# A change to a kernel

A Trainium2 kernel in raw Bass. Each change is traced through the code before it is run; then its result is given, and at the end why.

## The inputs

From the reference program:

~~~python
D_MODEL = 1024
BATCH = 1
SEQ = 256
DEPTH = 2
D_MIX = D_MODEL
CONV_W = D_MIX // 4
CONV_K = 31
POOL_W = D_MIX // 4
POOL_WINDOWS = (2, 4, 8, 16)
POOL_G = 4
POOL_GW = POOL_W // POOL_G
HEAD_DIM = 64
ATTN_W = D_MIX // 2
N_HEADS = ATTN_W // HEAD_DIM
IDX_HEADS = 4
IDX_DIM = 64
TOPK_MAX = 256
Q_BLOCK = 128
ROPE_THETA = 10000.0
PLE_DIM = 256
EPS = 1e-6
SPLITS = (CONV_W, CONV_W, CONV_W,
          POOL_W, POOL_W,
          ATTN_W, ATTN_W, ATTN_W, ATTN_W,
          IDX_HEADS * IDX_DIM, IDX_DIM, IDX_HEADS)
D_IN = 3 * CONV_W + 2 * POOL_W + 4 * ATTN_W + IDX_HEADS * IDX_DIM + IDX_DIM + IDX_HEADS
CTX_LEN = 256
GRID_W = 64
NEG_INF = -1e30
GLA_HEADS = 6
GLA_DK = 32
GLA_DV = 64
GLA_LOWRANK = 16
GLA_TAU = 16.0
GLA_CHUNK = 16
ROPE_BASE = 10000.0
SC_WIDTH = 256
SC_GROUPS = 4
NA_HEADS = 6
NA_DH = 64
NA_WIN_ROWS = 8
NA_WIN_COLS = 16
FFN_DIM = 2816
GLA_QK = GLA_HEADS * GLA_DK
GLA_V = GLA_HEADS * GLA_DV
NA_W = NA_HEADS * NA_DH
_drawn_inputs = setup_inputs
def setup_inputs(seed=0):
    out = dict(first_inputs(seed))
    for name, value in second_inputs(seed + 1).items():
        if name != "x":
            out[name + "_2"] = value
    return out
def setup_inputs(seed=0):
    import zlib
    import numpy as np
    out = dict(_drawn_inputs(seed))
    spreads = {}
    factors = {'conv_dw_b': 4.73,
     'conv_ln_b': 8.0,
     'conv_pw_b': 5.814,
     'pool_b': 6.271,
     'gla_wg2_fw_2': 2.916,
     'gla_bg_fw_2': 8.0,
     'gla_wg2_bw_2': 2.872,
     'gla_bg_bw_2': 8.0,
     'gla_norm_g_2': 6.386,
     'sc_conv_b_2': 8.0,
     'na_rpb_2': 64.0,
     'ffn_conv_b_2': 7.119,
     'norm_ffn_g_2': 2.962}
    for name, (base, spread) in spreads.items():
        noise = np.random.default_rng([zlib.crc32(name.encode()), seed]).standard_normal(out[name].shape)
        drawn = base * np.exp(spread * noise) if base else spread * noise
        out[name] = __import__('jax').numpy.asarray(drawn.astype(out[name].dtype))
    for name, factor in factors.items():
        out[name] = (out[name] * factor).astype(out[name].dtype)
    return out
~~~

## The kernel

This version passes the check below. Parts that the changes do not touch are left out, as marked.

~~~python
from contextlib import ExitStack
import numpy as np
import concourse.bass as bass
from concourse import mybir
F32 = mybir.dt.float32
F32R = mybir.dt.float32r
ALU = mybir.AluOpType
ACT = mybir.ActivationFunctionType
AX_X = mybir.AxisListType.X
P = 128
T = 256
TC = 512
TT = T // P
NTOK = TC // P
D = 1024
KS = D // P
DEPTH = 2
UNIT = 1024
EPS = 1e-6
# ... lines 20 to 49 left out
FT = FFN // P
# ... lines 51 to 59 left out
VW = 384
# ... lines 61 to 81 left out
BESIDE_ROWS = (5, 4)
# ... lines 83 to 98 left out
    def add(ws, unsplit=False):
        widths.extend(ws)
        native.extend([unsplit] * len(ws))
    def rows(units):
        rows_at.extend([len(widths) + AHEAD] * units)
# ... lines 104 to 143 left out
def build(nc, ws, prm, cc, c1, c2, xt, ptin, mat1, wgp, nab, out):
    with ExitStack() as ctx:
        sems = {}
        def S(name):
            if name not in sems:
                sems[name] = ctx.enter_context(nc.semaphore(name))
            return sems[name]
# ... lines 151 to 153 left out
        NHI = sb(ctx, "NHI", [P, KS, TC], F32R)
        NLO = sb(ctx, "NLO", [P, KS, TC], F32R)
# ... lines 156 to 162 left out
        CV2 = sb(ctx, "CV2", [P, KS, 40])
# ... lines 164 to 169 left out
        def prm_col(name, i=0, n=1):
            a = PC[name] + i
            return PRM[:, a:a + n]
# ... lines 173 to 218 left out
        GS = sb(mix, "GS", [P, 4, 24])
# ... lines 220 to 223 left out
        GQ = sb(st, "GQ", [P, 3072])
# ... lines 225 to 238 left out
        SQ2 = sb(st, "SQ2", [P, KS, TC])
# ... lines 240 to 247 left out
        bank = [ctx.enter_context(nc.psum_tensor(f"bank{i}", [P, 512], F32)) for i in range(8)]
# ... lines 249 to 261 left out
        GTA = GQ[:, 1536:3072].rearrange("p (i k) -> p i k", i=4)
# ... lines 263 to 295 left out
        class Side:
            def __init__(self, eng, name):
                self.eng, self.name, self.seen, self.u, self.r, self.tile = eng, name, {}, 0, 0, 0
            def nth(self, name, k=1):
                self.seen[name] = self.seen.get(name, 0) + k
                return self.seen[name]
# ... lines 302 to 307 stand in the diff
        def ends_pair(it, uc=False):
            return it[1] == TT - 1 and it[3] == uc
        SH1, SC1, G1, SH2, SC2, G2 = (KS * i for i in range(6))
        block = ctx.enter_context(nc.Block())
        @block.sync
        def _(sp):
# ... lines 314 to 316 left out
            for u in range(NU):
# ... lines 318 to 321 left out
                if u >= RAW:
# ... lines 323 to 325 left out
                    elif NATIVE[w]:
                        sp.wait_ge(S("unit_done"), w + 1)
# ... lines 328 to 335 left out
        def _(pool):
            me = Side(pool, "pool")
            nc.gpsimd.memset(CV2[:], 0.0).then_inc(S("cv_zeroed"), 1)
# ... lines 339 to 360 left out
            for l in range(DEPTH):
# ... lines 362 to 364 left out
                nt = 4 if l < DEPTH - 1 else 2
# ... lines 366 to 392 left out
        def _(pe):
# ... lines 394 to 398 left out
            def unit():
                u = me.u
                me.u += 1
                k = SPLIT_NO[u]
                pe.wait_ge(S("lo_ready"), k + 1)
                return WHI[:, k % SPL, :], WLO[:, k % SPL, :]
            def rows(b, s0=0, s1=KS, at=0, tiles=1):
                if s0 == 0 and at == 0 and b in held:
                    pe.wait_ge(*held[b])
                for s in range(s0, s1):
                    u = R_AT[me.r]
                    if s % 2 == 0:
                        pe.wait_ge(S(f"raw{u % RAW}"), 16 * (u // RAW + 1))
                    g = 32 * (s % 4)
                    ins = nc.tensor.matmul(bank[b][g:g + 32, :], CV2[:, s, 8 - 2 * at:40 - 2 * at],
                                           RAWB[:, u % RAW, (s % 2) * 512:(s % 2 + 1) * 512],
                                           start=(s < 4 and at == 0), stop=(s >= 4 and at == tiles - 1))
                    if s % 2 == 1:
                        ins.then_inc(S("row_done"), 1)
                        me.r += 1
            def columns(b, tiles=1):
                pe.wait_ge(S("rows_copied"), me.nth("rows_copied"))
                for j in range(4):
                    ins = nc.tensor.matmul(bank[b][:, 2 * tiles * j:2 * tiles * (j + 1)], ROWS[:, j * P:(j + 1) * P],
                                           cst("sel")[:, 0:2 * tiles], start=True, stop=True)
                ins.then_inc(S("cols_ready"), 1)
                read_by(b, "mod_done")
            def fm(slabs, n, rhs, freed, given=None, given_from=0, order=None, b=None):
# ... lines 427 to 431 left out
                for i, s in enumerate(order):
                    if i % 8 == 0:
                        hi, lo = unit()
# ... lines 435 to 437 left out
                    xh, xl = rhs(s)
# ... lines 439 to 445 left out
            def native(b, freed):
# ... lines 447 to 454 left out
                ins.then_inc(S("unit_done"), 1)
                read_by(b, freed)
            def fm_side_by_side(tiles, n, rhs, freed, given, order=range(KS), pause=None, between=None):
# ... lines 458 to 464 left out
                for i, s in enumerate(order):
                    if i == pause:
                        between()
                    pe.wait_ge(S(given), me.nth(given))
                    w = slice(s * P, (s + 1) * P)
                    xh, xl = rhs(s)
                    for b, (hi, lo) in zip(bs, ws_):
# ... lines 472 to 474 left out
                        ins = nc.tensor.matmul(o, lo[:, w], xh, start=False, stop=(i == KS - 1))
                        if i == KS - 1:
                            ins.then_inc(S("unit_done"), 1)
                for b in bs:
                    read_by(b, freed)
# ... lines 480 to 497 stand in the diff
                for b in range(b0, b0 + tts):
                    read_by(b, "v_freed")
# ... lines 500 to 517 stand in the diff
                for u in range(3):
                    units[u] = unit()
                    part(u, units, (2, 3), "c_split", False)
# ... lines 521 to 526 left out
                for u in range(3):
                    part(u, units, (0, 1), "x_split", True)
# ... lines 529 to 535 stand in the diff
            def x_new(s):
                return NHI[:, s, T:TC], NLO[:, s, T:TC]
# ... lines 538 to 541 left out
            def stats_behind(m, n, sq):
# ... lines 543 to 546 left out
                nt, last = n // P, sq.shape[1] - 2
# ... lines 548 to 624 left out
            def spread_scales(given, done, n=TT):
                pe.wait_ge(S(given), me.nth(given))
# ... lines 627 to 631 left out
            for l in range(DEPTH):
                zb = NZ1 * l
                def beside_values1(u):
# ... lines 635 to 639 left out
                    if u == 2 - l:
                        pe.wait_ge(S("ld_cst"), 16)
# ... lines 642 to 649 stand in the diff
                    pe.wait_ge(S("z_freed"), zb + z + k)
# ... lines 651 to 762 left out
                def ple():
                    hi, lo = unit()
                    for j in range(4):
                        b = me.next_tile()
                        if b in held:
                            pe.wait_ge(*held[b])
                        for k in range(2):
                            w = slice((2 * j + k) * P, (2 * j + k + 1) * P)
                            nc.tensor.matmul(bank[b][:, 0:T], hi[:, w], PLEH[:, 0, k, :], start=(k == 0), stop=False)
                            nc.tensor.matmul(bank[b][:, 0:T], hi[:, w], PLEH[:, 1, k, :], start=False, stop=False)
                            ins = nc.tensor.matmul(bank[b][:, 0:T], lo[:, w], PLEH[:, 0, k, :], start=False, stop=(k == 1))
                        ins.then_inc(S("unit_done" if j == 3 else "ple_ready"), 1)
                        read_by(b, "ple_freed")
                for t in range(NZ1):
# ... lines 777 to 782 left out
                    else:
# ... lines 784 to 789 stand in the diff
                    if t == 1:
# ... lines 791 to 830 left out
            for l in range(DEPTH):
                uc = l < DEPTH - 1
# ... lines 833 to 1035 left out
                        ins.then_inc(S("gpv_done"), 1)
                        read_by(O_BANK[pr], "og_read")
# ... lines 1038 to 1047 stand in the diff
                    return nc.tensor.matmul(bk[:, 0:nk], ZB[half(e), Z2["nq"] + pr, o + qt * P:o + (qt + 1) * P],
                                            ZB[half(e), Z2["nk"] + pr, o:TC], start=True, stop=True)
                def pv2(j, it, bk):
                    pr, qt, nk, own = it
                    o, k0 = (T, 2) if own else (0, 0)
                    for kt in range(nk // P):
                        for e in range(2):
                            h = 2 * pr + e
                            ins = nc.tensor.matmul(bk[half(e), o + qt * P:o + (qt + 1) * P],
                                                   V2[:, k0 + kt, VW + h * 64:VW + (h + 1) * 64],
# ... lines 1058 to 1067 stand in the diff
                held[4] = (S("t_ready"), me.nth("t_ready", KS))
                fm_side_by_side(AHEAD, n, rhs, "up_freed", "x_split")
                columns(5)
# ... lines 1071 to 1082 left out
        def _(act):
            me = Side(act, "act")
            split = 0
            def A(out, in_, func=ACT.Copy, **kw):
                return nc.scalar.activation(out, in_, func, **kw)
            def split_to(n):
                nonlocal split
                while split < min(n, NW):
# ... lines 1091 to 1095 left out
                    if k >= SPL:
                        act.wait_ge(S("unit_done"), SPLIT_W[k - SPL] + 1)
                    A(WHI[:, k % SPL, 0:w], RAWB[:, u % RAW, 0:w]).then_inc(S("hi_ready"), 1)
            def rest(n=1):
                for _ in range(n):
                    me.u += 1
                    split_to(me.u + AHEAD)
# ... lines 1103 to 1110 stand in the diff
                        ins = A(NHI[:, s, w], TB2[:, s, w], ACT.Identity, bias=MOD[:, l, shift + s, c:c + 1])
                    ins.then_inc(S("xh_ready"), 1)
# ... lines 1113 to 1120 left out
            def guess(m, g, given):
                act.wait_ge(S(given), me.nth(given))
                A(g, m, ACT.Abs_reciprocal_sqrt).then_inc(S("rs_guess"), 1)
            def squares(n, sq, s, k):
                A(sq[:, k:k + 2, 0:n], X[:, s:s + 2, 0:n], ACT.Square).then_inc(S("sq_ready"), 1)
            summed = [0]
            def residual(n, units, sq):
                ring = sq.shape[1]
                for m in range(KS + 2):
                    if m < KS:
                        rest(units)
                    if m >= 3 and m % 2 == 1 and m < KS:
                        act.wait_ge(S("wo_freed"), me.nth("wo_freed", 2))
                        if m - 3 >= ring:
                            act.wait_ge(S("sq_used"), 2 * summed[0] + (m - 5) // 2)
                        squares(n, sq, m - 3, min(m - 3, ring - 2))
                    if m >= KS:
                        act.wait_ge(S("wo_freed"), me.nth("wo_freed"))
                        if m == KS and m - 2 >= ring:
                            act.wait_ge(S("sq_used"), 2 * summed[0] + (m - 4) // 2)
                        k = min(KS, ring) - 2 + m - KS
                        A(sq[:, k, 0:n], X[:, m - 2, 0:n], ACT.Square).then_inc(S("sq_ready"), 1)
                summed[0] += 1
                me.tile += KS
# ... lines 1145 to 1179 left out
            for l in range(DEPTH):
                if l == 0:
                    for k in range(KS // 2):
                        act.wait_ge(S(f"ld_x{k}"), 16)
                        for s in (2 * k, 2 * k + 1):
# ... lines 1185 to 1207 stand in the diff
                        j = k - 1
# ... lines 1209 to 1213 left out
                    if k < n:
# ... lines 1215 to 1221 left out
                        for e in range(2):
                            A(L1[:, s, e, 0:nk], L1[:, s, e, 0:nk], ACT.Identity, scale=ST1[:, s, 3, e:e + 1]).then_inc(S("p_ready"), 1)
                def beside(t):
                    if t == 1:
                        for qt in range(TT):
                            act.wait_ge(S("wi_ready"), me.nth("wi_ready"))
                            A(WI[:, qt, :], bank[6 + qt][:, 64:64 + IDXH]).then_inc(S("wi_freed"), 1)
                    if l > 0 and t == 0:
                        act.wait_ge(S("ld_ctx"), 16)
                    if l > 0 and 1 <= t <= 4:
                        A(PL[:, 2 * t - 2:2 * t, :], X[:, 2 * t - 2:2 * t, T:TC], ACT.Square).then_inc(S("csq_ready"), 1)
# ... lines 1233 to 1247 left out
                for t in range(UNDIVIDED, NZ1):
# ... lines 1249 to 1253 left out
                    A(Z[:, t, :], bank[t % 4 if t < ATTEND_FROM - 1 else t % 2][:, 0:T], ACT.Identity,
                      bias=prm_col(f"bin{l}", t)).then_inc(S("z_freed"), 1)
# ... lines 1256 to 1289 left out
                    if t == 22:
                        act.wait_ge(S("pw_ready"), me.nth("pw_ready"))
                        act.wait_ge(S("pb_ready"), l + 1)
                        for m in range(2):
                            ins = A(YP[:, m, :], bank[5][:, m * T:(m + 1) * T], ACT.Identity, bias=PB[:, m:m + 1],
                                    scale=prm_col(f"pools{l}", m))
# ... lines 1296 to 1308 left out
                def ple(u):
                    if u == 0:
                        rest()
                    for j in range(4):
                        if j < 3:
                            act.wait_ge(S("ple_ready"), me.nth("ple_ready"))
                        else:
                            act.wait_ge(S("unit_done"), me.u)
# ... lines 1317 to 1328 stand in the diff
                split_hi(T, CT, 0, "y_ready", range(2))
                for m in range(KS):
                    rest()
# ... lines 1332 to 1337 left out
                for m in range(KS + 2):
# ... lines 1339 to 1348 left out
                    if l > 0 and m < KS:
                        act.wait_ge(S("tc_ready"), m + 1)
                        A(NHI[:, m, T:TC], TBC[:, m, :], ACT.Identity, bias=MOD[:, 0, SH1 + m, 1:2]).then_inc(S("xh_ready"), 1)
# ... lines 1352 to 1357 left out
            for l in range(DEPTH):
                uc = l < DEPTH - 1
                n = TC if uc else T
                seqs = 2 if uc else 1
# ... lines 1362 to 1372 stand in the diff
                    A(gate_part(GTA, i), bank[GATE_BANK[i]][:, 0:VW].rearrange("p (t k) -> p t k", t=2),
                      ACT.Abs).then_inc(S("act_chain"), 1)
                def tile(i):
                    unit()
# ... lines 1377 to 1390 left out
                def fold_last_heads():
                    act.wait_ge(S("rope_done"), me.nth("rope_done", 3))
                    A(K45[0:64, :], ZB[64:P, Z2["gqk"], :])
                    A(K45[64:P, :], ZB[64:P, Z2["gqk"], :]).then_inc(S("act_chain"), 1)
                    act.wait_ge(S("act_chain"), me.nth("act_chain"))
                    A(ZB[64:P, Z2["gqk"], :], ZB[0:64, Z2["gqk"], :]).then_inc(S("qk_folded"), 1)
                def cross_exponentials():
# ... lines 1398 to 1407 left out
                    A(EQ0[:], BG[:, :, 0:T], ACT.Exp).then_inc(S("ex_ready"), 1)
                def query_exponentials():
                    act.wait_ge(S("eq_centred"), me.nth("eq_centred"))
                    A(EQ[:, :, 0:n], EQ[:, :, 0:n], ACT.Exp).then_inc(S("ex_ready"), 1)
                def key_exponentials(j):
                    act.wait_ge(S("ek_centred"), me.nth("ek_centred"))
                    a, b = ((0, 320), (320, 672), (672, 1184))[j]
                    A(EK[:, a * 2 * seqs:b * 2 * seqs], EK[:, a * 2 * seqs:b * 2 * seqs], ACT.Exp).then_inc(S("ex_ready"), 1)
                def output_hi(k):
                    act.wait_ge(S("yo_ready"), me.nth("yo_ready"))
                    A(NHI[:, k, 0:n], ZB[:, Z2["r"] + k, 0:n]).then_inc(S("xh_ready"), 1)
                if l == 0:
                    for s in range(KS):
                        if s == 4:
                            rest()
# ... lines 1423 to 1451 stand in the diff
                        for j in range(3):
# ... lines 1453 to 1463 left out
                    if i == 13:
                        act.wait_ge(S("z_freed"), me.nth("z_freed", 13))
                        A(ZB[:, Z2["r"]:Z2["r"] + 3, 0:n], ZB[:, Z2["r"]:Z2["r"] + 3, 0:n], ACT.Silu).then_inc(S("rsilu_ready"), 1)
# ... lines 1467 to 1476 left out
                def end_of_gated(i):
                    if i == 0:
                        guess(GS[:, 0, 0:12 * seqs], GS[:, 2, 0:12 * seqs], "oms_eps")
                    if i == 1:
# ... lines 1481 to 1487 stand in the diff
                    if ends_pair(it, uc):
# ... lines 1489 to 1491 left out
                        A(NHI[:, 5 + k, 0:n], OY[:, k, 0:n]).then_inc(S("xh_ready"), 1)
                if l == 0:
                    act.wait_ge(S("o_freed"), me.nth("o_freed", 2 * DEPTH))
# ... lines 1495 to 1500 stand in the diff
                shift_hi(l, n, SH2)
                act.wait_ge(S("x_split"), me.nth("x_split", KS))
                for p in range(FT + 2):
                    if p < FT:
                        for w in range(2):
# ... lines 1506 to 1509 left out
                            A(CF[:, w, p % 3, 0:n], bank[me.next_tile()][:, 0:n], ACT.Identity,
                              bias=prm_col(f"fb{l}", j), scale=prm_col(f"fw{l}", 2 * FT + j)).then_inc(S("centre_ready"), 1)
                        if uc and up_end(2 * p):
                            copy_rows(up_group(2 * p)[0], up_group(2 * p)[2])
                    if 1 <= p < FT + 1:
                        act.wait_ge(S("up_freed"), me.nth("up_freed", 2))
                        A(CF[:, 0, (p - 1) % 3, 0:n], CF[:, 0, (p - 1) % 3, 0:n], ACT.Silu).then_inc(S("fsilu_ready"), 1)
# ... lines 1517 to 1523 left out
        def _(dve):
# ... lines 1525 to 1537 left out
            def rest(n=1):
                for _ in range(n):
                    me.u += 1
                    split_to(me.u + AHEAD)
            def unit(n=1):
                rest(n)
                dve.wait_ge(S("unit_done"), me.u)
            def rsqrt(m, g, t, out, done="dve_chain"):
                dve.wait_ge(S("rs_guess"), me.nth("rs_guess"))
                for o, last in ((g, "dve_chain"), (out, done)):
                    V.scalar_tensor_tensor(t, m, -0.5, g, ALU.mult, ALU.mult).then_inc(S("dve_chain"), 1)
                    dve.wait_ge(S("dve_chain"), me.nth("dve_chain"))
                    V.tensor_tensor(t, t, g, ALU.mult).then_inc(S("dve_chain"), 1)
                    dve.wait_ge(S("dve_chain"), me.nth("dve_chain"))
                    V.scalar_tensor_tensor(o, t, 1.5, g, ALU.add, ALU.mult).then_inc(S(last), 1)
                    dve.wait_ge(S(last), me.nth(last))
# ... lines 1554 to 1564 left out
            def stats(n):
                nt = n // P
# ... lines 1567 to 1585 left out
            def modulation(b, tiles=1):
                l, first = taken[0] // ROW_TILES, 4 * (taken[0] % ROW_TILES)
                taken[0] += tiles
                dve.wait_ge(S("cols_ready"), me.nth("cols_ready"))
                for i in range(tiles):
                    at = slice(first + 4 * i, first + 4 * i + 4)
                    made = bank[b][:, 0:8 * tiles].rearrange("p (j r c) -> p j r c", j=4, c=2)[:, :, i, :]
                    ins = V.tensor_tensor(MOD[:, l, at, :], made, bl(prm_col(f"bada{l}", at.start, 4), 2), ALU.add)
                ins.then_inc(S("mod_done"), 1)
            taken = [0]
            def softmax(items, bias, lbuf, stb, scale, together, between=None):
                n = len(items)
                for i in range(n + 1):
                    if i < n:
# ... lines 1600 to 1603 left out
                        for e in range(2):
                            V.tensor_tensor_reduce(out=lbuf[:, k, e, 0:nk], in0=bank[(2 * i + e) % 3][:, 0:nk], in1=bias(items[i], e),
                                                   scale=1.0, scalar=-3.0e38, op0=ALU.add, op1=ALU.max,
                                                   accum_out=stb[:, k, 0, e:e + 1]).then_inc(S("s_freed"), 1)
                        dve.wait_ge(S("s_freed"), me.nth("s_freed", 2))
                        V.tensor_scalar(stb[:, k, 1, :], stb[:, k, 0, :], -scale, None, ALU.mult).then_inc(S("l_ready"), 1)
# ... lines 1610 to 1628 left out
            for l in range(DEPTH):
                if l == 0:
                    dve.wait_ge(S("ld_gain"), 16)
                    for k in range(KS // 2):
                        for s in (2 * k, 2 * k + 1):
                            unscaled_lo(l, s)
# ... lines 1635 to 1645 stand in the diff
                    if s < KS:
                        V.scalar_tensor_tensor(Y1[:, s, :], X[:, s, 0:T], prm_col(f"norm{l}", s), MS1[:, 3, :],
# ... lines 1648 to 1655 left out
                if l == 0:
                    dve.wait_ge(S("ld_prm"), 16)
# ... lines 1658 to 1718 left out
                def attend(k):
                    n = len(ITEMS1)
                    if k < n:
# ... lines 1722 to 1725 left out
                        for e in range(2):
                            V.tensor_tensor_reduce(out=L1[:, s, e, 0:nk], in0=bank[2 + e][:, 0:nk], in1=MB[:, qt, 0:nk],
                                                   scale=1.0, scalar=-3.0e38, op0=ALU.add, op1=ALU.max,
# ... lines 1729 to 1800 left out
                def lows(src, slabs, first):
                    for m in slabs:
                        dve.wait_ge(S("xh_ready"), me.nth("xh_ready"))
                        V.tensor_tensor(NLO[:, first + m, 0:T], src[:, m, :], NHI[:, first + m, 0:T].bitcast(F32),
                                        ALU.subtract).then_inc(S("y_split"), 1)
                split_to(me.u + 1 + AHEAD)
                dve.wait_ge(S("cstat_ready"), me.nth("cstat_ready"))
# ... lines 1808 to 1818 stand in the diff
                    gated(CT, (m,), 0, 0)
                lows(CT, range(2), 0)
                if l > 0:
                    V.scalar_tensor_tensor(GM[:], MOD[:, 0, SC1:SC1 + KS, :], 1.0, bl(prm_col("nmix0", 0, KS), 2),
                                           ALU.add, ALU.mult).then_inc(S("dve_chain"), 1)
                    dve.wait_ge(S("dve_chain"), me.nth("dve_chain"))
                    V.tensor_tensor(GF[:], GM[:, :, 0], prm_col("fin1", 0, KS), ALU.mult).then_inc(S("gf_made"), 1)
# ... lines 1826 to 1865 left out
            V.tensor_scalar(GR[:, 0, TT:], sums[:, :, 0], EPS, None, ALU.add).then_inc(S("dve_chain"), 1)
            dve.wait_ge(S("dve_chain"), me.nth("dve_chain"))
            V.scalar_tensor_tensor(GR[:, 0, 0:TT], GR[:, 0, TT:], EPS, sums[:, :, 1], ALU.mult, ALU.add).then_inc(S("ms_eps"), 1)
# ... lines 1869 to 1872 left out
            for s in range(KS + 1):
# ... lines 1874 to 1878 left out
                if s >= 1:
                    dve.wait_ge(S("xh_ready"), me.nth("xh_ready"))
                    dve.wait_ge(S("t_ready"), me.nth("t_ready"))
                    V.scalar_tensor_tensor(NLO[:, s - 1, 0:T], TB2[:, s - 1, 0:T], MOD[:, 0, SH1 + s - 1, 0:1],
                                           NHI[:, s - 1, 0:T].bitcast(F32), ALU.add, ALU.subtract).then_inc(S("x_split"), 1)
# ... lines 1884 to 1894 stand in the diff
                            ins = V.scalar_tensor_tensor(TB2[:, s, w], X[:, s, w], GM[:, s, c:c + 1], bank[4][:, w], ALU.mult, ALU.mult)
                    if s < KS:
                        ins.then_inc(S("t_ready"), 1)
                    if s >= 1:
                        dve.wait_ge(S("xh_ready"), me.nth("xh_ready"))
                        dve.wait_ge(S("t_ready"), me.nth("t_ready"))
                        for c in range(n // T):
                            w = slice(c * T, (c + 1) * T)
# ... lines 1903 to 1911 stand in the diff
                    for c in range(n // T):
                        w = slice(c * T, (c + 1) * T)
                        ins = V.scalar_tensor_tensor(X[:, m, w], b[:, w], MOD[:, l, gate + m, c:c + 1], X[:, m, w],
                                                     ALU.mult, ALU.add)
                    ins.then_inc(S("wo_freed"), 1)
# ... lines 1917 to 1919 left out
            for l in range(DEPTH):
                uc = l < DEPTH - 1
                n = TC if uc else T
                seqs = 2 if uc else 1
                nt = 2 * seqs
                if uc:
# ... lines 1926 to 1933 stand in the diff
                    dve.wait_ge(S("rot_ready"), me.nth("rot_ready"))
# ... lines 1935 to 1940 left out
                def short_conv(k):
# ... lines 1942 to 1945 left out
                    V.tensor_scalar(x, a, w[1], prm_col(f"scbias{l}", k), ALU.mult, ALU.add).then_inc(S("dve_chain"), 1)
# ... lines 1947 to 2047 left out
                def output(k):
                    z = ZB[:, Z2["r"] + k, 0:n]
# ... lines 2050 to 2060 stand in the diff
                    V.tensor_tensor(z, z, bank[O_BANK[k]][:, 0:n], ALU.mult).then_inc(S("yo_ready"), 1)
                def output_lo(k):
                    dve.wait_ge(S("xh_ready"), me.nth("xh_ready"))
                    V.tensor_tensor(NLO[:, k, 0:n], ZB[:, Z2["r"] + k, 0:n], NHI[:, k, 0:n].bitcast(F32),
# ... lines 2065 to 2069 left out
                for u in range(4):
                    rest()
                    if u == 1:
                        dve.wait_ge(S("ld_c2"), 16 * 2 * (l + 1))
                        for t in range(3):
# ... lines 2075 to 2081 stand in the diff
                                                   0.0, gate_part(GTA, k), ALU.min, ALU.subtract).then_inc(S("g_ready"), 1)
# ... lines 2083 to 2104 left out
                for i in range(nt):
                    masks(i)
                for k in range(3):
# ... lines 2108 to 2123 stand in the diff
                def bias2(it, e):
# ... lines 2125 to 2133 left out
                softmax(items2(uc), bias2, L2, ST2, 1.0, False, end_of_gated)
                for k in range(3):
# ... lines 2136 to 2143 stand in the diff
                for p in range(FT + 2):
                    if p == 2:
                        modulation(5)
                    if uc and up_end(2 * p - 4):
# ... lines 2148 to 2363 left out
~~~

## The check

Each version is built for the chip and then run in the instruction-level simulator with its race detector on. The run must end, and the outputs must be finite and agree with the reference within bounds. A version can fail by a data race, a semaphore race, a deadlock, NaN or inf, wrong values, a read of memory that it has not written, or a refusal by the build. The simulator fills memory that was never written with NaN and refuses most reads of bytes that still belong to an earlier tile. The race detector takes semaphore waits and drains, with what follows from them, as order. Queue order serves between TensorE's matmuls and transposes, except in the row-tile case below; on another engine it does not order a compute instruction's write after an earlier compute instruction's read, whatever the distance. It also counts as data races, when nothing orders them, two engines on one PSUM bank and 32-partition quadrant, reads included; two matmuls from different row tiles of one tiling mode into one bank and quadrant; and two Pool instructions in which different Q7 cores both read or both write the same 16 partitions, the cores being counted from each operand's start partition. A wait on an engine's compute instruction covers its earlier compute instructions. Most reads of SBUF or PSUM bytes last written under another tensor's name are refused, padding included.

## Change 1, to the kernel above

~~~diff
--- before.py
+++ after.py
@@ -302,6 +302,8 @@
             def next_tile(self):
                 self.tile += 1
                 return (self.tile - 1) % 4
+            def from_bank_0(self):
+                self.tile += -self.tile % 4
         def items2(uc):
             return [(pr, qt, T if own else TC, own) for pr in range(NAH // 2) for own in ((False, True) if uc else (False,))
                     for qt in range(TT)]
@@ -480,18 +482,22 @@
             def tm(tts, w, given=None, between=None, b0=0):
                 for u in range(4):
                     hi, lo = unit()
-                    for k in range(2):
+                    if given is not None and u == 3:
+                        pe.wait_ge(S(given), me.nth(given, 2))
+                    for i in range(2 * tts):
+                        k, t = (i // tts, i % tts) if u < 3 else (i % 2, i // 2)
                         s, c = 2 * u + k, slice(k * w, (k + 1) * w)
-                        if given is not None:
+                        if given is not None and u < 3 and t == 0:
                             pe.wait_ge(S(given), me.nth(given))
-                        for t in range(tts):
-                            if s == 0 and b0 + t in held:
-                                pe.wait_ge(*held[b0 + t])
-                            o = bank[b0 + t][:, 0:w]
-                            xh, xl = NHI[:, s, t * P:(t + 1) * P], NLO[:, s, t * P:(t + 1) * P]
-                            nc.tensor.matmul(o, xh, hi[:, c], start=(s == 0), stop=False)
-                            nc.tensor.matmul(o, xl, hi[:, c], start=False, stop=False)
-                            ins = nc.tensor.matmul(o, xh, lo[:, c], start=False, stop=(s == 7))
+                        if s == 0 and b0 + t in held:
+                            pe.wait_ge(*held[b0 + t])
+                        o = bank[b0 + t][:, 0:w]
+                        xh, xl = NHI[:, s, t * P:(t + 1) * P], NLO[:, s, t * P:(t + 1) * P]
+                        nc.tensor.matmul(o, xh, hi[:, c], start=(s == 0), stop=False)
+                        nc.tensor.matmul(o, xl, hi[:, c], start=False, stop=False)
+                        ins = nc.tensor.matmul(o, xh, lo[:, c], start=False, stop=(s == 7))
+                        if s == 7 and t < tts - 1:
+                            ins.then_inc(S("v_made"), 1)
                     ins.then_inc(S("unit_done"), 1)
                     if between is not None:
                         between(u)
@@ -500,18 +506,21 @@
             def first_values():
                 def part(u, units, tokens, given, done):
                     hi, lo = units[u]
-                    for k in range(2):
+                    for i in range(4):
+                        k, t = (i // 2, tokens[i % 2]) if u < 3 else (i % 2, tokens[i // 2])
                         s, c = 2 * u + k, slice(k * VW, (k + 1) * VW)
-                        pe.wait_ge(S(given), me.nth(given))
-                        for t in tokens:
-                            b = (t + 2) % 4
-                            if s == 0 and b in held:
-                                pe.wait_ge(*held[b])
-                            o = bank[b][:, 0:VW]
-                            xh, xl = NHI[:, s, t * P:(t + 1) * P], NLO[:, s, t * P:(t + 1) * P]
-                            nc.tensor.matmul(o, xh, hi[:, c], start=(s == 0), stop=False)
-                            nc.tensor.matmul(o, xl, hi[:, c], start=False, stop=False)
-                            ins = nc.tensor.matmul(o, xh, lo[:, c], start=False, stop=(s == 7))
+                        if i in (0, 2) and u < 3 or i < 2 and u == 3:
+                            pe.wait_ge(S(given), me.nth(given))
+                        b = (t + 2) % 4
+                        if s == 0 and b in held:
+                            pe.wait_ge(*held[b])
+                        o = bank[b][:, 0:VW]
+                        xh, xl = NHI[:, s, t * P:(t + 1) * P], NLO[:, s, t * P:(t + 1) * P]
+                        nc.tensor.matmul(o, xh, hi[:, c], start=(s == 0), stop=False)
+                        nc.tensor.matmul(o, xl, hi[:, c], start=False, stop=False)
+                        ins = nc.tensor.matmul(o, xh, lo[:, c], start=False, stop=(s == 7))
+                        if s == 7 and t != 1:
+                            ins.then_inc(S("v_made"), 1)
                     if done:
                         ins.then_inc(S("unit_done"), 1)
                 units = {}
@@ -529,7 +538,7 @@
                 units[3] = unit()
                 part(3, units, (2, 3), "c_split", False)
                 part(3, units, (0, 1), "x_split", True)
-                for b in (2, 3, 0, 1):
+                for b in range(4):
                     read_by(b, "v_freed")
             def x_lat(s):
                 return NHI[:, s, 0:T], NLO[:, s, 0:T]
@@ -642,8 +651,6 @@
                         spread_scales("r_tok", "r_spread")
                         read_by(4, "r_copied")
                 tm(TT, 512, "u_split", beside_values1, b0=6)
-                if l == 0:
-                    pe.wait_ge(S("c_ready"), me.nth("c_ready"))
                 def rotate(g):
                     name, k = ROPES1[g]
                     z, b = Z1[name], 4 + g // 5
@@ -784,6 +791,7 @@
                         native(b, "z_freed")
                     if t in ROWS1:
                         i = ROWS1.index(t)
+                        pe.wait_ge(S("c_ready"), 1)
                         rows(5, 4 * (i % 2), 4 * (i % 2) + 4, i // 2, 2)
                     if t == ROW_GROUP_AT:
                         columns(5, 2)
@@ -1038,10 +1046,11 @@
                 def end_of_gated(i):
                     if i == 0:
                         output_means()
-                    if i == 1:
+                    if i == 2:
                         output_scales()
-                    if i >= 1 and i - 1 < 2 * BESIDE_ROWS[l]:
-                        rows(3, 4 * ((i - 1) % 2), 4 * ((i - 1) % 2) + 4, (i - 1) // 2, BESIDE_ROWS[l])
+                    h = i - (3 if uc else 1)
+                    if 0 <= h < 2 * BESIDE_ROWS[l]:
+                        rows(3, 4 * (h % 2), 4 * (h % 2) + 4, h // 2, BESIDE_ROWS[l])
                 def score2(it, e, bk):
                     pr, qt, nk, own = it
                     o = T if own else 0
@@ -1058,10 +1067,12 @@
                                                    PT2[:, j % 2, e, kt * P:(kt + 1) * P], start=(kt == 0), stop=(kt == nk // P - 1))
                     return ins
                 attention(items2(uc), score2, L2, lambda e: (4 + e, 0), pv2, uc, end_of_gated)
-                columns(3, BESIDE_ROWS[l])
                 pe.wait_ge(S("y_split"), me.nth("y_split", 5))
+                me.from_bank_0()
                 for m in range(KS):
                     fm(KS, n, rhs, "wo_freed", "y_split" if m == 0 else None, 5)
+                    if m == 1:
+                        columns(3, BESIDE_ROWS[l])
                     stats_behind(m, n, SQ2)
                 rows(5)
                 spread_scales("r_tok", "r_spread", n // P)
@@ -1103,8 +1114,15 @@
             def unit(n=1):
                 rest(n)
                 act.wait_ge(S("unit_done"), me.u)
-            def shift_hi(l, n, shift):
+            def made_values(j, n):
+                if j < n - 1:
+                    act.wait_ge(S("v_made"), me.nth("v_made"))
+                else:
+                    act.wait_ge(S("unit_done"), me.u)
+            def shift_hi(l, n, shift, rests=()):
                 for s in range(KS):
+                    if s in rests:
+                        rest()
                     act.wait_ge(S("t_ready"), me.nth("t_ready"))
                     for c in range(n // T):
                         w = slice(c * T, (c + 1) * T)
@@ -1185,23 +1203,27 @@
                             unscaled_hi(l, s)
                         squares(T, Y1, 2 * k, 2 * k)
                         split_to((1, 1, 2, 2)[k])
-                    act.wait_ge(S("ld_prm"), 16)
-                    act.wait_ge(S("cv_zeroed"), 1)
-                    A(CV2[:, :, 8:10], prm_col("cvec", 0, 2 * KS).rearrange("p (s c) -> p s c", c=2), ACT.Silu).then_inc(S("c_ready"), 1)
+                rest(2 if l == 0 else 1)
                 guess(GR[:, 0, 0:TT], GR[:, 2, 0:TT], "ms_eps")
+                if l > 0:
+                    rest()
                 zb = NZ1 * l
                 for s in range(KS):
-                    if s % 2 == 0:
+                    if s in (2, 5):
                         rest()
                     if s == 0:
                         act.wait_ge(S("r_spread"), l + 1)
                         A(MS1[:, 3, :], bank[4][:, 0:T]).then_inc(S("r_copied"), 1)
                     act.wait_ge(S("t_ready"), me.nth("t_ready"))
                     A(NHI[:, s, T:TC], Y1[:, s, :]).then_inc(S("xh_ready"), 1)
-                act.wait_ge(S("unit_done"), me.u)
                 act.wait_ge(S("r_tok"), me.nth("r_tok"))
                 for t in range(TT):
+                    made_values(t, TT)
                     A(V1[:, t, :], bank[6 + t][:], ACT.Identity, scale=GR[:, 3, t:t + 1]).then_inc(S("v_freed"), 1)
+                if l == 0:
+                    act.wait_ge(S("ld_prm"), 16)
+                    act.wait_ge(S("cv_zeroed"), 1)
+                    A(CV2[:, :, 8:10], prm_col("cvec", 0, 2 * KS).rearrange("p (s c) -> p s c", c=2), ACT.Silu).then_inc(S("c_ready"), 1)
                 def attend(k):
                     n = len(ITEMS1)
                     if 1 <= k <= n:
@@ -1317,12 +1339,12 @@
                         A(PL[:, 4 * u + j, :], bank[me.next_tile()][:, 0:T]).then_inc(S("ple_freed"), 1)
                 ple(0)
                 rest()
+                ple(1)
                 split_hi(T, YP, 0, "y_ready", range(2), 2)
                 act.wait_ge(S("cn_ready"), me.nth("cn_ready"))
                 for k in range(2):
                     ins = A(CV[:, k, :], CV[:, k, :], ACT.Silu, bias=prm_col(f"lnb{l}", k), scale=prm_col(f"lng{l}", k))
                 ins.then_inc(S("conv_silu"), 1)
-                ple(1)
                 for m in range(2):
                     act.wait_ge(S("pw_ready"), me.nth("pw_ready"))
                     A(CT[:, m, :], bank[6 + m][:, 0:T], ACT.Identity, bias=prm_col(f"pwb{l}", m)).then_inc(S("pw_freed"), 1)
@@ -1362,11 +1384,12 @@
                 if l > 0:
                     guess(GR[:, 0, :], GR[:, 2, :], "ms_eps")
                     copy_rows(7)
-                    shift_hi(l, TC, SH1)
+                    shift_hi(l, TC, SH1, (2, 5))
                     act.wait_ge(S("x_split"), me.nth("x_split", KS))
                 def values(v):
-                    for t in range(4):
-                        b = (t + 2) % 4 if l == 0 and v == 0 else t
+                    for b in range(4):
+                        t = (b + 2) % 4 if l == 0 and v == 0 else b
+                        made_values(b, 4)
                         A(V2[:, t, v * VW:(v + 1) * VW], bank[b][:, 0:VW]).then_inc(S("v_freed"), 1)
                 def gate_abs(i):
                     act.wait_ge(S("gate_ready"), me.nth("gate_ready"))
@@ -1423,29 +1446,28 @@
                         act.wait_ge(S("t_ready"), me.nth("t_ready"))
                         A(NHI[:, s, 0:T], TB2[:, s, 0:T], ACT.Identity, bias=MOD[:, l, SH1 + s, 0:1]).then_inc(S("xh_ready"), 1)
                     act.wait_ge(S("x_split"), me.nth("x_split", KS))
-                    unit(2)
+                    rest(2)
                     values(0)
                 else:
-                    unit(4)
+                    rest(2)
                     values(0)
                 for i in range(NFIRST):
                     tile(i)
                     if l == 0 and i == ROWS2[1]:
                         copy_rows(7)
-                for u in range(4):
+                for u in range(3):
                     unit()
-                    if u >= 2:
-                        gate_abs(2 * u - 4)
-                        gate_abs(2 * u - 3)
+                    if u >= 1:
+                        gate_abs(2 * u - 2)
+                        gate_abs(2 * u - 1)
+                rest()
+                act.wait_ge(S("act_chain"), me.nth("act_chain", 4))
+                A(GTA, GTA, ACT.Exp, scale=-1.0).then_inc(S("act_chain"), 1)
+                act.wait_ge(S("act_chain"), me.nth("act_chain"))
+                A(GTA, GTA, ACT.Ln, bias=1.0).then_inc(S("gln_ready"), 1)
                 values(1)
                 for i in range(NFIRST, NZ2):
                     tile(i)
-                    if i == 4:
-                        act.wait_ge(S("act_chain"), me.nth("act_chain", 4))
-                        A(GTA, GTA, ACT.Exp, scale=-1.0).then_inc(S("act_chain"), 1)
-                    if i == 5:
-                        act.wait_ge(S("act_chain"), me.nth("act_chain"))
-                        A(GTA, GTA, ACT.Ln, bias=1.0).then_inc(S("gln_ready"), 1)
                     if i == 6:
                         fold_last_heads()
                     if i == 7:
@@ -1481,7 +1503,7 @@
                         act.wait_ge(S("sc_ready"), me.nth("sc_ready", 2))
                         for k in range(2):
                             A(NHI[:, 3 + k, 0:n], ZB[:, Z2["scx"] + k, 0:n]).then_inc(S("xh_ready"), 1)
-                    if i == 2:
+                    if i == 3:
                         for k in range(3):
                             output_hi(k)
                 def done2(it):
@@ -1495,6 +1517,7 @@
                 softmax(items2(uc), L2, PT2, ST2, 1.0, done2, False, end_of_gated)
                 copy_rows(3, BESIDE_ROWS[l])
                 act.wait_ge(S("y_split"), me.nth("y_split", KS))
+                me.from_bank_0()
                 residual(n, 1, SQ2)
                 guess(GR[:, 0, 0:n // P], GR[:, 2, 0:n // P], "ms_eps")
                 copy_rows(5)
@@ -1635,11 +1658,14 @@
                         split_to((1, 1, 2, 2)[k])
                         if k > 0:
                             gather_squares(k)
+                rest(2 if l == 0 else 1)
                 dve.wait_ge(S("ms_ready"), me.nth("ms_ready"))
                 V.tensor_scalar(GR[:, 0, 0:TT], bank[4][:, 0:TT], EPS, None, ALU.add).then_inc(S("ms_eps"), 1)
                 rsqrt(*(GR[:, i, 0:TT] for i in (0, 2, 1, 3)), "r_tok")
+                if l > 0:
+                    rest()
                 for s in range(KS + 1):
-                    if s % 2 == 0 and s < KS:
+                    if s in (2, 5):
                         rest()
                     if s == 0:
                         dve.wait_ge(S("r_copied"), l + 1)
@@ -1808,11 +1834,11 @@
                 V.tensor_scalar(MS1[:, 0, :], bank[5][:, 0:T], EPS, None, ALU.add).then_inc(S("cvar_eps"), 1)
                 lows(OB, range(4), 4)
                 rsqrt(MS1[:, 0, :], MS1[:, 2, :], MS1[:, 1, :], MS1[:, 3, :])
+                rest(2)
                 V.tensor_tensor(CV[:], CV[:], bc(MS1[:, 3, :], 2), ALU.mult).then_inc(S("cn_ready"), 1)
                 dve.wait_ge(S("silu_ready"), 3 * l + 3)
                 dve.wait_ge(S("yp_ready"), l + 1)
                 gated(YP, range(2), 2, 2)
-                rest(2)
                 lows(YP, range(2), 2)
                 for m in range(2):
                     dve.wait_ge(S("pw_freed"), me.nth("pw_freed"))
@@ -1884,11 +1910,13 @@
             for s in range(KS):
                 V.scalar_tensor_tensor(X[:, s, 0:T], X[:, s, 0:T], prm_col("fin1", s), bank[4][:, T:TC],
                                        ALU.mult, ALU.mult).then_inc(S("x_new"), 1)
-            def modulate(l, n, gain, shift, scale):
+            def modulate(l, n, gain, shift, scale, rests=()):
                 V.scalar_tensor_tensor(GM[:], MOD[:, l, scale:scale + KS, :], 1.0, bl(prm_col(gain, 0, KS), 2),
                                        ALU.add, ALU.mult).then_inc(S("dve_chain"), 1)
                 dve.wait_ge(S("dve_chain"), me.nth("dve_chain"))
                 for s in range(KS + 1):
+                    if s in rests:
+                        rest()
                     for c in range(n // T):
                         w = slice(c * T, (c + 1) * T)
                         if s < KS:
@@ -1903,9 +1931,11 @@
                             ins = V.scalar_tensor_tensor(NLO[:, s - 1, w], TB2[:, s - 1, w], MOD[:, l, shift + s - 1, c:c + 1],
                                                          NHI[:, s - 1, w].bitcast(F32), ALU.add, ALU.subtract)
                         ins.then_inc(S("x_split"), 1)
-            def residual(l, n, gate, units, sq):
+            def residual(l, n, gate, units, sq, beside=None):
                 for m in range(KS):
                     rest(units)
+                    if m == 2 and beside is not None:
+                        beside()
                     add_squares(m, n, sq)
                     dve.wait_ge(S("unit_done"), me.u)
                     b = bank[me.next_tile()]
@@ -1926,8 +1956,8 @@
                     rest(2)
                 else:
                     stats(TC)
-                    modulate(l, TC, f"nmix{l}", SH1, SC1)
-                    rest(4)
+                    modulate(l, TC, f"nmix{l}", SH1, SC1, (2, 5))
+                    rest(2)
                     modulation(7)
                 def rope(t):
                     z = ZB[:, t, 0:T]
@@ -2050,11 +2080,9 @@
                     dve.wait_ge(S("osq_ready"), me.nth("osq_ready"))
                     V.scalar_tensor_tensor(z, bank[O_BANK[k]][:, 0:n], prm_col(f"glag{l}"), z,
                                            ALU.mult, ALU.mult).then_inc(S("og_read"), 1)
-                def output_rsqrt():
-                    w = 6 * nt
+                def output_eps():
                     dve.wait_ge(S("oms_ready"), me.nth("oms_ready"))
-                    V.tensor_scalar(GS[:, 0, 0:w], bank[4][:, 0:w], EPS, None, ALU.add).then_inc(S("oms_eps"), 1)
-                    rsqrt(GS[:, 0, 0:w], GS[:, 2, 0:w], GS[:, 1, 0:w], GS[:, 3, 0:w], "ors_ready")
+                    V.tensor_scalar(GS[:, 0, 0:6 * nt], bank[4][:, 0:6 * nt], EPS, None, ALU.add).then_inc(S("oms_eps"), 1)
                 def output_norm(k):
                     z = ZB[:, Z2["r"] + k, 0:n]
                     dve.wait_ge(S("osc_ready"), me.nth("osc_ready"))
@@ -2075,7 +2103,7 @@
                             rope(t)
                 for i in range(NFIRST, NZ2):
                     rest()
-                    if i == 6:
+                    if i == 5:
                         dve.wait_ge(S("gln_ready"), me.nth("gln_ready"))
                         for k in range(4):
                             V.scalar_tensor_tensor(gate_part(GT, k), bank[GATE_BANK[k]][:, 0:VW].rearrange("p (t k) -> p t k", t=2),
@@ -2108,16 +2136,18 @@
                     output(k)
                 def end_of_gated(i):
                     if i == 0:
-                        output_rsqrt()
+                        output_eps()
                     if i == 1:
+                        rsqrt(*(GS[:, j, 0:6 * nt] for j in (0, 2, 1, 3)), "ors_ready")
+                    if i == 2:
                         for k in range(3):
                             output_norm(k)
-                    if i == 2:
+                    if i == 3:
                         for k in range(2):
                             dve.wait_ge(S("xh_ready"), me.nth("xh_ready"))
                             V.tensor_tensor(NLO[:, 3 + k, 0:n], ZB[:, Z2["scx"] + k, 0:n], NHI[:, 3 + k, 0:n].bitcast(F32),
                                             ALU.subtract).then_inc(S("y_split"), 1)
-                    if i == 3:
+                    if i == 4:
                         for k in range(3):
                             output_lo(k)
                 dve.wait_ge(S("nb_zeroed"), l + 1)
@@ -2136,8 +2166,8 @@
                     dve.wait_ge(S("xh_ready"), me.nth("xh_ready"))
                     V.tensor_tensor(NLO[:, 5 + k, 0:n], OY[:, k, 0:n], NHI[:, 5 + k, 0:n].bitcast(F32),
                                     ALU.subtract).then_inc(S("y_split"), 1)
-                modulation(3, BESIDE_ROWS[l])
-                residual(l, n, G1, 1, SQ2)
+                me.from_bank_0()
+                residual(l, n, G1, 1, SQ2, lambda: modulation(3, BESIDE_ROWS[l]))
                 dve.wait_ge(S("wo_freed"), me.nth("wo_freed", KS))
                 stats(n)
                 modulate(l, n, f"nffn{l}", SH2, SC2)
~~~

### Trace

1. Hunks in diff order.
- `from_bank_0` rounds `tile` up to a multiple of 4.
- `tm`: the fourth unit runs token-major; new semaphore `v_made`.
- `first_values`: the same; `read_by` order becomes banks 0..3.
- PE's `c_ready` wait moves to `ROWS1`.
- PE `end_of_gated`: `output_scales` at 2; rows of bank 3 start at 3 if `uc`, else 1.
- `columns(3, ...)` goes behind m=1, after `from_bank_0`.
- ACT: `made_values`; rests inside `shift_hi`; first-mixer rests regrouped; CV2 Silu after V1; `ple(1)` earlier.
- ACT: `values` in bank order; gate Abs, Exp and Ln earlier; `output_hi` at 3.
- DVE: matching rests, `rest(2)` before CV, GT at i=5, `end_of_gated` stages shifted, `modulation(3, ...)` at m=2.

2. `tm` with tts=2. For u<3, k=i//2 and t=i%2: slabs 2u and 2u+1, each with both tokens, one `given` wait per slab. At u=3 it waits 2 at once, then (k,t) = (0,0),(1,0),(0,1),(1,1). Total 6+2=8, as before. s=7,t=0 raises `v_made`; i=3 is s=7,t=1 and carries `unit_done`. `start` is s=0 only. In `made_values`, j=0 takes one `v_made` and j=1 takes `unit_done`. With tts=4, `v_made` rises three times and `values` waits three times. ACT reads one bank while PE writes another, so no bank is shared. Closed.

3. `first_values`. u=3 with tokens (2,3): t=2 goes to bank 0, t=3 to bank 1, both raise `v_made`. Tokens (0,1): t=0 goes to bank 2 and raises it; t=1 goes to bank 3 with `unit_done`. ACT takes b=0..3 with t=(b+2)%4 = 2,3,0,1. `read_by` is in the same order, so each held value names the right `v_freed`. Waits per part are two for every u. Consistent.

4. Could PE read CV2 before its Silu? `rows` reads CV2; the printed first-mixer use is now preceded by `pe.wait_ge(S("c_ready"), 1)`. The only increment is at l=0, so 1 is the right constant. ACT waits `ld_prm` and `cv_zeroed` first. The ACT work moved ahead of that `ld_prm` wait (guess, MS1, NHI, V1) names no `prm_col` in the printed lines. Ordered.

5. First-mixer rests. l=0: rest(2), then s=2 and s=5, total 4. l=1: 1+1+2=4. DVE counts the same. The risk is a cycle between DVE's `ms_ready` wait and a split that waits on PE. The unscaled slabs are made before these rests, so PE can run units 0, 1, 2 up to its spread. Besides `r_spread` and the waits in its own split, ACT's s=2 rest needs t_ready of slabs 0 and 1, which DVE issues before its own s=2 rest. No cycle appears; SPL and AHEAD stand in left-out lines.

6. `modulate`/`shift_hi` with (2,5). Rests 2+2=4 replace 4 on both engines. DVE at s=2 needs ACT's hi half; ACT reaches its s=2 rest after t_ready of slab 1, already issued. At s=5, slabs 0 and 1 have x_split, so the first values unit can finish. Closed on these lines.

7. `ple(1)` now precedes `conv_silu` on ACT. A hang would need PE to place its pointwise matmuls between the two `ple()` calls; those calls are in left-out lines. The printed side is coherent: ACT has rested twice, and DVE's `rest(2)` moves ahead of the CV multiply. The order of `ple_ready` and `ple_freed` is unchanged. Left open.

8. Gates. Old: u=2,3 read gates 0,1 and 2,3; new: u=1,2, then `rest()`, total 4 units. `gate_abs` waits for `gate_ready`, so an early read is excluded. The rest at u=2 has split beyond the fourth unit, so PE can go on. Four `act_chain` increments, a wait for four, Exp, a wait, Ln: the counts match. DVE at i=5 still waits `gln_ready`.

9. `end_of_gated`. DVE eps 0, ACT guess 0, DVE rsqrt 1, PE scales 2, DVE norm 2, ACT hi 3, DVE lo 4. Each consumer is at or after its producer's index. Is the row count still reached? l=0 needs h=0..9, i=3..12, with 12 items. The old code at l=1 needed i=1..8 with 6 items, so the PE loop reaches at least n+2 if its length is n plus a constant; for n=12 that is 14, enough. Layer 1 is unchanged.

10. Does `xh_ready` change order? Besides the three `output_hi`, `done2` raises it at the end of a pair: item 1 at l=1. If `done2` for item 1 came before i=3's `output_hi`, DVE's `output_lo` would pass early. The PE loop reaching n+2 suggests PV trails by three, putting that `done2` near i=4. The ACT softmax body is left out, so this is probable, not shown. Likewise `output_scales` at i=2 writes the O_BANK banks among the transposes in banks 4 and 5; O_BANK's values are left out.

11. Moved columns. After `from_bank_0` on PE, ACT and DVE, tiles m=0,1,2,3 are banks 0..3. Bank 3 holds rows until `columns` waits `rows_copied` after m=1; ACT copies them before `residual`. `read_by(3, "mod_done")` makes m=3 wait. DVE runs `modulation` at m=2, before waiting on unit m=2, needing only PE's m=1. No deadlock.

12. Is MOD ready for G1? `residual` reads `MOD[:, l, gate + m]` from m=0, and modulation now comes at m=2. The first mixer's two passes give `columns(5, 2)` each: four tiles, columns 0..15, if both are consumed. One bank-7 tile at l=0 gives 16..19, so the five beside tiles would be 20..39 and G1's 20 is first read at m=4. For l=1, four tiles ending at 43 start at 28, past G1. This fits BESIDE_ROWS=(5,4), and at l=0 the five tiles end with SC2 at 39. The m=4 read is ordered: bank 3's m=3 matmul waits `mod_done`, and DVE waits that unit.

13. Weighing. Counts and bank hand-offs agree in every printed place. The riskiest new access is `columns(3, ...)` inside the fm loop, closed by `from_bank_0` with `held[3]` on `mod_done`. What remains is in left-out lines: the ACT order around `done2`, O_BANK, and PE's `ple` position. The forecast is a pass, with a data race the likeliest alternative.

Verdict before the run: it passes the check (chance of passing: 66 in 100).

### Result

The version passed the check. It also gave the right result on a Trainium2 chip.

## Why change 1 passed

A near version failed with a data race:

~~~text
PsumBankConflict: PSUM bank conflict (core 0): Activation READ(bank3) and the earlier PE WRITE(bank3) both use PSUM bank 3, partitions 0-31, and nothing orders them: the earlier instruction is PE instruction #3188 and engine Activation is only synchronized with PE instructions through #3181.
Prior Instruction I-4854 :  PE Matmult out=[dt.float32@bank3_set:[[512, 128], [1, 512]]] in=[dt.float32r@NHI_set+1024:[[4096, 128], [1, 512]], dt.float32r@WHI_set+2304:[[3072, 128], [1, 128]]] start_tensor_calc=False stop_tensor_calc=False tile_size=(128, 128) tile_position=(0, 0) 
[cut]
~~~

From that version to this one:

~~~diff
--- before.py
+++ after.py
@@ -303,4 +303,6 @@
                 self.tile += 1
                 return (self.tile - 1) % 4
+            def from_bank_0(self):
+                self.tile += -self.tile % 4
         def items2(uc):
             return [(pr, qt, T if own else TC, own) for pr in range(NAH // 2) for own in ((False, True) if uc else (False,))
@@ -1067,4 +1069,5 @@
                 attention(items2(uc), score2, L2, lambda e: (4 + e, 0), pv2, uc, end_of_gated)
                 pe.wait_ge(S("y_split"), me.nth("y_split", 5))
+                me.from_bank_0()
                 for m in range(KS):
                     fm(KS, n, rhs, "wo_freed", "y_split" if m == 0 else None, 5)
@@ -1515,4 +1518,5 @@
                 copy_rows(3, BESIDE_ROWS[l])
                 act.wait_ge(S("y_split"), me.nth("y_split", KS))
+                me.from_bank_0()
                 residual(n, 1, SQ2)
                 guess(GR[:, 0, 0:n // P], GR[:, 2, 0:n // P], "ms_eps")
@@ -2163,4 +2167,5 @@
                     V.tensor_tensor(NLO[:, 5 + k, 0:n], OY[:, k, 0:n], NHI[:, 5 + k, 0:n].bitcast(F32),
                                     ALU.subtract).then_inc(S("y_split"), 1)
+                me.from_bank_0()
                 residual(l, n, G1, 1, SQ2, lambda: modulation(3, BESIDE_ROWS[l]))
                 dve.wait_ge(S("wo_freed"), me.nth("wo_freed", KS))
~~~

The likeliest break is bank 3. The change moves `columns(3, BESIDE_ROWS[l])` from before the output projection to after its m=1 tile, so the row sums stay in bank 3 while `fm` writes tiles in the banks that `next_tile` picks. `me.from_bank_0()` on PE, ACT and DVE makes m=0 to 3 use banks 0 to 3. `columns` waits for `rows_copied` first, and its `read_by(b, "mod_done")` holds m=3 until DVE has read the columns.

The near version lacks exactly those three calls and the helper. Its message names an Activation read of bank 3 and an earlier PE matmul into bank 3, 512 columns wide, from NHI and WHI, with Activation synchronized only through an earlier PE instruction. That fits a projection tile put in bank 3 too early, with `copy_rows(3, ...)` likely the read; the message does not name the reading line, and the tile's m is not printed.

The deciding rule, from the PSUM skill page, the check and the message, is that two engines on one bank and quadrant must be ordered. The page measured this collision on trn2 for ScalarE reads against TensorE writes; no chip run of the near version is shown.

The trace in hindsight. Step 11 decided it: `from_bank_0` puts the first four tiles in banks 0 to 3, `rows_copied` guards the columns, and `mod_done` holds m=3. The near version's failure ties to those calls.

Step 5's "SPL and AHEAD", step 7's `ple` order, step 9's PE loop length, and step 10's `done2` place and O_BANK rested on left-out lines or a guess. The pass settles them for the simulator's check, and the separate chip run gave the right result. Step 12's column counts assume how the left-out row units are consumed.

To carry over. When a read of a PSUM bank is moved into a loop that rotates through banks, compute the rotation's value at loop entry on every engine and check that the held bank is not reused before its readers finish.
